# A change to a kernel

A Trainium2 kernel in raw Bass. Each change is traced through the code before it is run; then its result is given, and at the end why.

## The inputs

From the reference program:

~~~python
D_MODEL = 1024
BATCH = 1
SEQ = 256
DEPTH = 1
HEAD_DIM = 64
A_GROUPS = 4
A_WIDTH = A_GROUPS * HEAD_DIM
CHUNK = 128
B_HEADS = 6
B_WIDTH = B_HEADS * HEAD_DIM
DIL_PAIRS = ((128, 1), (512, 4), (2048, 16))
C_HEADS_PER_GROUP = 2
C_GROUPS = len(DIL_PAIRS)
C_HEADS = C_GROUPS * C_HEADS_PER_GROUP
C_WIDTH = C_HEADS * HEAD_DIM
C_DILATIONS = tuple(d for (w, d) in DIL_PAIRS for _ in range(C_HEADS_PER_GROUP))
N_OFFSETS = DIL_PAIRS[0][0] // DIL_PAIRS[0][1] + 1
MIX_WIDTH = A_WIDTH + B_WIDTH + C_WIDTH
IN_WIDTH = 2 * A_WIDTH + 3 * B_WIDTH + 3 * C_WIDTH
Q_BLOCK = 128
D_FF = 2816
CONV_WIDTH = 3
ROPE_THETA = 10000.0
EPS = 1e-6
N_MOD = 6
DEPTH_2 = 2
GRID_W = 64
N_HEADS = 16
N_KV_HEADS = 4
HEAD_DIM_2 = D_MODEL // N_HEADS
GROUP = N_HEADS // N_KV_HEADS
ATTN_QKV = N_HEADS * HEAD_DIM_2 + 2 * N_KV_HEADS * HEAD_DIM_2
GLA_HEADS = 4
GLA_DK = D_MODEL // 2 // GLA_HEADS
GLA_DV = D_MODEL // GLA_HEADS
GLA_QK = GLA_HEADS * GLA_DK
GLA_V = GLA_HEADS * GLA_DV
def setup_inputs(seed=0):
    out = dict(first_inputs(seed))
    for name, value in second_inputs(seed + 1).items():
        if name != "x":
            out[name + "_2"] = value
    return out
def setup_inputs(seed=0):
    import zlib
    import numpy as np
    out = dict(_drawn_inputs(seed))
    spreads = {}
    factors = {'g_sgu': 3.627,
     'conv_b': 2.971,
     'attn_q_norm_2': 8.0,
     'attn_k_norm_2': 6.744,
     'gla_b_gate_2': 3.091,
     'gla_out_norm_2': 3.114}
    for name, (base, spread) in spreads.items():
        noise = np.random.default_rng([zlib.crc32(name.encode()), seed]).standard_normal(out[name].shape)
        drawn = base * np.exp(spread * noise) if base else spread * noise
        out[name] = __import__('jax').numpy.asarray(drawn.astype(out[name].dtype))
    for name, factor in factors.items():
        out[name] = (out[name] * factor).astype(out[name].dtype)
    return out
~~~

## The kernel

This version passes the check below. Parts that the changes do not touch are left out, as marked.

~~~python
from contextlib import ExitStack
import numpy as np
import concourse.bass as bass
from concourse import mybir
ALU = mybir.AluOpType
ACT = mybir.ActivationFunctionType
AX = mybir.AxisListType
F32 = mybir.dt.float32
F32R = mybir.dt.float32r
P = 128
D = 1024
S = 256
KT = D // P
TT = S // P
HD = 64
# ... lines 16 to 23 left out
SP3 = 3 * P
# ... lines 25 to 55 left out
def constants():
# ... lines 57 to 66 left out
    win = []
    for dil in (1, 4, 16):
        for qb, width in ((0, P), (1, S)):
            back = (qb * P + r)[:, None] - np.arange(width)[None, :]
            ok = (back >= 0) & (back % dil == 0) & (back <= 128 * dil)
            win.append(np.where(ok, 0.0, -1e30))
    out["window"] = np.concatenate(win, 1)
# ... lines 74 to 81 left out
    out["head_mean"] = (k // HD == q // HD) / HD
    out["head_pick"] = (r[:, None] // HD == np.arange(2)[None, :]) / HD
    out["after"], out["twice"] = np.tile(k > q, (1, TT)), np.tile(1.0 + (k == q), (1, TT))
    out["scan_fwd"] = np.broadcast_to(t % P != 0, (P, S))
    out["scan_bwd"] = np.broadcast_to(t % P != P - 1, (P, S))
    inv = (f(10000.0) ** (-np.arange(0, HD, 2, dtype=f) / f(HD))).astype(f)
# ... lines 88 to 118 left out
def schedule():
    ada = [("ada", p, q) for p in range(2, 5) for q in range(4)]
    s = [("setup",), ("ada", 1, 0), ("ada", 1, 1), ("turn_x",), ("rows", 1), ("ada", 1, 2), ("ada", 1, 3),
         ("ada", 0, 0), ("root", 0), ("mod", 1), ("gains", 0), ("ada", 0, 1), ("ada", 0, 2), ("normed", 0), ("ada", 0, 3), ("mod", 0),
         ("scaled", 0)]
    extra = {0: [("angles",)], 1: [("rope", 0), ("rope", 1)], 2: [("rope", 2), ("rope", 3)], 3: [("rope", 4), ("rope", 5), ("w_sp",)],
             4: [("win_a", 0), ("win_a", 1), ("rows", 2), ("rows", 3), ("rows", 4)],
             5: [("win_a", 2)],
# ... lines 127 to 133 stand in the diff
                  ("win_d", 2), ("split", 1, 4), ("split", 1, 5), ("split", 1, 6), ("split", 1, 7)]}
    extra[5].append(("mod", 2))
    for n in range(11):
        s.append(("in", n))
        s += [ada.pop(0)] if n > 0 else []
        s += extra.get(n, [])
# ... lines 140 to 195 left out
def build(nc, a, out, known):
    marks, banks, counts, sems = {}, {}, {}, {}
    ctx = ExitStack()
    with ctx:
        def sb(name, shape, dt=F32):
            return ctx.enter_context(nc.sbuf_tensor(name, shape, dt))
# ... lines 202 to 205 left out
        def mark(name, *event, by=1):
            counts[name] = counts.get(name, 0) + by
            assert (name, *event) not in marks, (name, event)
            marks[(name, *event)] = (name, counts[name])
            return sem(name), by
# ... lines 211 to 213 left out
        def at(*event):
            name, value = (event[0], 1) if known is None else known[0][event]
            return sem(name), value
# ... lines 217 to 233 left out
        work = sb("work", [P, 8, S])
# ... lines 235 to 251 left out
        def area(first, n):
            return arena[:, first * S:(first + n) * S].rearrange("p (n s) -> p n s", s=S)
# ... lines 254 to 256 left out
        def evacuated(*job):
            name = "act_read" if known is not None and ("act_read", *job) in known[0] else "dve_read"
            return at(name, *job)
        def take(pe, *job):
            b = ring["set"][ring["n"] % len(ring["set"])]
            ring["n"] += 1
            if b in ring["last"]:
                pe.wait_ge(*evacuated(*ring["last"][b]))
            ring["last"][b] = job
            banks[job] = b
            return psum[b]
# ... lines 268 to 276 stand in the diff
        b_sp_b = arena[:, 45 * S:46 * S].rearrange("p (m s) -> p m s", m=2)
        def stick(h):
            if h < 4:
                return arena[:, 21 * S + h * SP3:21 * S + (h + 1) * SP3]
            return work[:, 6 * (h - 4):6 * (h - 4) + 2, :].rearrange("p n s -> p (n s)")[:, 0:SP3]
        def win_p(h):
            return arena[:, 36 * S + h * SP3:36 * S + (h + 1) * SP3]
        def win_pt(h):
            return arena[:, 27 * S + h * SP3:27 * S + (h + 1) * SP3]
        ff_g, ff_v, ff_s = area(0, 2), area(2, 2), area(4, 2)
        aq, ak, v2 = area(6, 8), area(14, 2), area(16, 2)
        att_p = area(22, 8).rearrange("p (b q) s -> p b q s", b=4)
        att_pt = area(30, 8).rearrange("p (b q) s -> p b q s", b=4)
        squares_g, spare, k_sq = area(22, 8), area(46, 2), area(20, 2)
        qx, q_sq, turned = area(38, 4), area(42, 2), area(44, 2)
        k_x, k_rms = area(18, 2), area(0, 2)
        gq, gk, gr, z_t = area(6, 4), area(10, 4), area(22, 8), area(30, 1)
        gv = arena[:, 14 * S:22 * S].rearrange("p (t c) -> p t c", t=TT)
        qe = area(31, 8).rearrange("p (h n) s -> p h n s", n=2)
        ke = area(39, 8).rearrange("p (h n) s -> p h n s", n=2)
        pair = area(0, 4).rearrange("p (b t) s -> p b t s", b=2)
        gla_sq, mid = work[:, 4:8, :], small[:, 0:4].rearrange("p (n t) -> p n t", n=2)
        g_last = ada[:, 1, :]
        w_gate = ada[96:128, 0, :].rearrange("p (n e) -> p n e", n=2)
        x_rows = work[:, :, :].rearrange("p n s -> p (n s)").rearrange("p (t c) -> p t c", t=TT)
# ... lines 302 to 311 left out
        block = ctx.enter_context(nc.Block())
        @block.sync
        def _(sp):
# ... lines 315 to 318 left out
            def sources(key):
# ... lines 320 to 333 left out
                if kind == "qkv":
# ... lines 335 to 338 left out
                    return [(P * j + HD * e, column_chunk(w, c0 + S * e + HD * j, HD)) for j in range(2) for e in range(2)], KT
# ... lines 340 to 347 left out
            def load_rows(j):
                at_row = 0
                for name, n in ROWS[j].items():
                    if name in ("q_norm", "k_norm"):
                        g = a[f"attn_{name}_2"]
                        for e in range(2):
                            sp.dma_start(rows[at_row:at_row + 1, j, e * HD:(e + 1) * HD], g)\
# ... lines 355 to 381 left out
            for n, key in enumerate(STREAM):
# ... lines 383 to 391 left out
                if key[0] == "wo":
                    w = a["attn_w_o_2"][0][:, key[1] * S:(key[1] + 1) * S]
                    w = w.rearrange("(t e j p) c -> t e p j c", t=2, e=2, j=4)
                    for t, e in ((0, 0), (0, 1), (1, 0), (1, 1)):
                        event = (n,) if (t, e) == (1, 1) else (n, "part", t, e)
                        sp.dma_start(wview(raw, slot, KT)[HD * e:HD * e + HD, 4 * t:4 * t + 4, :], w[t, e])\
# ... lines 398 to 401 left out
                    dst = wview(raw, slot, kt)[:, :, c0:c0 + src.shape[2]]
                    event = (n,) if j == len(parts) - 1 else (n, "part", j)
                    sp.dma_start(dst, src).then_inc(*mark(f"raw_landed{slot}", *event, by=16))
            for t in range(TT):
                for half in range(2):
                    r = slice(512 * half, 512 * half + 512)
                    sp.wait_ge(*at("y_rows", t, half))
# ... lines 409 to 418 stand in the diff
            def weights_upto(n):
                while done["hi"] <= min(n, len(SPLITS) - 1):
                    m = done["hi"]
                    r = LOAD_OF[SPLITS[m]]
                    act.wait_ge(*landed(r))
                    if m >= SPLIT_SLOTS:
                        act.wait_ge(*at("chunk_used", m - SPLIT_SLOTS))
                    act.activation(halved(w_hi, m % SPLIT_SLOTS, SPLITS[m]), halved(raw, r % RAW_SLOTS, SPLITS[m]),
                                   ACT.Copy).then_inc(*mark("w_hi", m))
# ... lines 428 to 430 left out
            def high(idx, k, src, func=ACT.Copy, **kw):
# ... lines 432 to 437 left out
            def unscaled(i):
                for k in range(KT):
                    act.wait_ge(*at("x_new", X_OF_NORM[i], k))
                    high(SET_OF_NORM[i], k, x_t[:, k, :], ACT.Identity, scale=norm_gain(i)[:, k:k + 1])
            def squares(i, n):
                for k in (2 * n, 2 * n + 1):
                    act.wait_ge(*at("x_new", X_OF_NORM.get(i, i), k))
                    if i == 3:
                        act.activation(squares_g[:, k, :], x_t[:, k, :], ACT.Square, scale=col("g_final", k))\
                            .then_inc(*mark("square", i, k))
                    else:
                        act.activation(work[:, k, :], x_t[:, k, :], ACT.Square).then_inc(*mark("square", i, k))
            def sums():
                act.wait_ge(*at("job", "sum", 2))
                act.activation(rstd[:, :], bank("sum", 2)[:, 0:S], ACT.Ln, scale=1.0 / D, bias=cst("eps"))\
                    .then_inc(*mark("log_first", 0))
                act.wait_ge(*at("log_first", 0))
                act.activation(spare[:, 0, :], rstd[:, :], ACT.Exp, scale=-1.0).then_inc(*mark("first_squared", 0))
                act.wait_ge(*at("dve_read", "sum", 2))
                act.activation(spare[:, 0, :], spare[:, 1, :], ACT.Ln, scale=1.0 / D, bias=cst("eps"))\
                    .then_inc(*mark("log_second", 0))
                act.wait_ge(*at("log_both", 0))
                act.activation(rstd_x[:, :], spare[:, 1, :], ACT.Exp, scale=-0.5).then_inc(*mark("rstd_both", 3))
                act.activation(rstd[:, :], rstd[:, :], ACT.Exp, scale=-0.5).then_inc(*mark("first_rstd", 0))
            def total(i):
                act.wait_ge(*at("job", "sum", i))
                dst = rstd
                act.activation(dst[:, :], bank("sum", i)[:, 0:S], ACT.Sqrt, scale=1.0 / D, bias=cst("eps"))\
                    .then_inc(*mark("act_read", "sum", i))
            def copy(job, dst, func=ACT.Copy, **kw):
                act.wait_ge(*at("job", *job))
                act.activation(dst, bank(*job)[:, 0:S], func, **kw).then_inc(*mark("act_read", *job))
# ... lines 470 to 476 left out
            def ada_sums(p, q):
                if q == 3:
# ... lines 479 to 481 left out
                    act.activation(ada[:, p % 2, 0:512], bank("ada", p)[:, :], ACT.Copy).then_inc(*mark("act_read", "ada", p))
            def turn_x():
                for j in range(4):
                    act.wait_ge(*at("job", "x", j))
                    act.activation(x_t[:, 2 * j:2 * j + 2, :], bank("x", j)[:, :].rearrange("p (k s) -> p k s", k=2),
                                   ACT.Copy).then_inc(*mark("act_read", "x", j))
                    for k in (2 * j, 2 * j + 1):
                        same(("x_new", 0, k), ("act_read", "x", j))
# ... lines 490 to 493 left out
            def root(i):
                if i == 0:
                    act.wait_ge(*at("x_new", 0, KT - 1))
                for k in range(KT):
                    act.wait_ge(*at("x_new", i, k))
                    act.activation(work[:, k, :], x_t[:, k, :], ACT.Square).then_inc(*mark("square", i, k))
                copy(("sum", i), rstd[:, :], ACT.Sqrt, scale=1.0 / D, bias=cst("eps"))
# ... lines 501 to 508 left out
            def take_in(n):
                ahead(("in", n))
                for m in range(2):
                    job = ("in", n, m)
                    t = 2 * n + m
                    if n < 3:
                        copy(job, cqk[:, t, :], scale=0.125 if t < 3 else 1.0)
                    elif n == IN_U:
                        act.wait_ge(*at("job", "w_sp", 0))
                        copy(job, u_t[:, m, :], ACT.Gelu_apprx_tanh)
# ... lines 519 to 530 stand in the diff
                        copy(job, vals[:, m, (n - 8) * S:(n - 7) * S])
            def v_norm():
                act.wait_ge(*at("v_sum", 0))
                act.activation(small[:, 8:16], small[:, 0:8], ACT.Sqrt, scale=1.0 / HD, bias=cst("eps"))\
                    .then_inc(*mark("v_root", 0))
            def stick_a(h):
                act.wait_ge(*at("job", "stick", h))
                if h in (0, 2):
                    act.preload_act_table_set("natural_log_exp_and_others")
                act.activation(stick(h), bank("stick", h)[:, 0:SP3], ACT.Abs).then_inc(*mark("stick_act", h, 0))
                act.wait_ge(*at("stick_act", h, 0))
                act.activation(stick(h), stick(h), ACT.Exp, scale=-1.0).then_inc(*mark("stick_act", h, 1))
                act.wait_ge(*at("stick_act", h, 1))
                act.activation(stick(h), stick(h), ACT.Ln, bias=cst("one")).then_inc(*mark("stick_act", h, 2))
            def stick_b(h):
                act.wait_ge(*at("stick_tail", h))
                act.activation(stick(h), bank("stick", h)[:, 0:SP3], ACT.Exp).then_inc(*mark("act_read", "stick", h))
            def win_a(h):
                act.wait_ge(*at("win_max", h))
                for q in range(TT):
                    pr = win_p(h)[:, 0:P] if q == 0 else win_p(h)[:, P:SP3]
                    act.activation(pr, pr, ACT.Exp, bias=small[:, 32 + 2 * h + q:33 + 2 * h + q],
                                   accum_out=small[:, 48 + 2 * h + q:49 + 2 * h + q]).then_inc(*mark("win_exp", h, q))
            def win_b():
                act.wait_ge(*at("win_rel", 0))
                act.activation(small[:, 64:76], small[:, 64:76], ACT.Exp).then_inc(*mark("win_factor", 0))
            def win_c(h):
                act.wait_ge(*at("job", "win_t", h))
                act.activation(win_pt(h), bank("win_t", h)[:, 0:SP3], ACT.Copy).then_inc(*mark("act_read", "win_t", h))
# ... lines 560 to 565 left out
            def ff_up(i):
                ahead(("gate", i))
                for f in range(2):
# ... lines 569 to 571 left out
                    act.activation(ff_g[:, f, :], bank("gate", i, f)[:, 0:S], ACT.Identity,
                                   scale=col("conv_w2", 2 * i + f), bias=col("conv_b", 2 * i + f))\
                        .then_inc(*mark("ff_newest", "gate", i, f))
                ahead(("val", i))
                for f in range(2):
# ... lines 577 to 579 left out
                    act.activation(ff_v[:, f, :], bank("val", i, f)[:, 0:S], ACT.Identity,
                                   scale=col("conv_w2", 22 + 2 * i + f), bias=col("conv_b", 22 + 2 * i + f))\
# ... lines 582 to 584 left out
                for f in range(2):
# ... lines 586 to 588 left out
                    act.activation(a_hi[:, 2 * (i % 2) + f, :], ff_v[:, f, :], ACT.Copy)\
# ... lines 590 to 595 left out
            def q_a(t):
# ... lines 597 to 601 left out
                act.activation(qx[:, t % 4, :], bank(*job)[:, 0:S], ACT.Identity, scale=small[:, 120:121])\
# ... lines 603 to 605 left out
                act.activation(q_sq[:, t % 2, :], bank(*job)[:, 0:S], ACT.Square).then_inc(*mark("act_read", *job))
# ... lines 607 to 609 left out
            def k_b(t):
                act.wait_ge(*at("job", "k_mean", t))
                act.activation(k_rms[:, t, :], bank("k_mean", t)[:, 0:S], ACT.Ln, bias=cst("eps"))\
                    .then_inc(*mark("act_read", "k_mean", t))
                act.wait_ge(*at("act_read", "k_mean", t))
                act.activation(k_rms[:, t, :], k_rms[:, t, :], ACT.Exp, scale=-0.5).then_inc(*mark("k_rstd", t))
# ... lines 616 to 619 left out
            def q_scale(c):
# ... lines 621 to 624 left out
                act.activation(f, f, ACT.Exp, scale=-0.5).then_inc(*mark("q_factor", c))
            def att_a(t):
# ... lines 627 to 629 left out
                for n in range(2):
                    for q in range(TT):
                        j = TT * n + q
                        act.activation(att_p[:, 2 * (t % 2) + n, q, :], bank("att", t, n)[:, q * S:(q + 1) * S], ACT.Exp,
                                       scale=q_mean[:, q, 2 * t + n:2 * t + n + 1], bias=pair_small(t, 1)[:, j:j + 1],
                                       accum_out=pair_small(t, 2)[:, j:j + 1])\
                            .then_inc(*(mark("act_read", "att", t, n) if q else mark("att_exp", t, n)))
            def att_b(t):
                for n in range(2):
# ... lines 639 to 641 left out
                    act.activation(att_pt[:, 2 * (t % 2) + n, :, :],
                                   bank("att_t", t, n)[:, :].rearrange("p (k s) -> p k s", k=TT), ACT.Copy)\
                        .then_inc(*mark("act_read", "att_t", t, n))
# ... lines 645 to 675 left out
            def gate(h):
# ... lines 677 to 685 left out
                act.activation(work[:, 0:2, :], work[:, 0:2, :], ACT.Exp, scale=-1.0).then_inc(*mark("gate_exp", h))
                act.wait_ge(*at("gate_exp", h))
                act.activation(work[:, 0:2, :], work[:, 0:2, :], ACT.Ln, bias=cst("one")).then_inc(*mark("gate_ln", h))
                act.wait_ge(*at("gate_sum", h, 1))
                act.activation(mid[:, :, :] if h == 0 else small[:, 4 * h:4 * h + 4].rearrange("p (n t) -> p n t", n=2),
                               work[:, 4:6, HD - 1::P], ACT.Exp, scale=1.0 / 16).then_inc(*mark("gate_mid", h))
                act.wait_ge(*at("gate_rel", h))
                act.activation(qe[:, h, :, :], work[:, 6:8, :], ACT.Exp, scale=1.0 / 16).then_inc(*mark("decay", h, 0))
                act.activation(ke[:, h, :, :], work[:, 6:8, :], ACT.Exp, scale=-1.0 / 16).then_inc(*mark("decay", h, 1))
            def mix(h):
# ... lines 696 to 698 left out
                act.activation(pair[:, h % 2, :, :], bank("pair_fwd", h)[:, :].rearrange("p (t s) -> p t s", t=TT),
                               ACT.Copy).then_inc(*mark("act_read", "pair_fwd", h))
# ... lines 701 to 707 left out
            def head_root(h):
                act.wait_ge(*at("job", "gla_sum", h))
                act.activation(work[:, h, :], bank("gla_sum", h)[:, 0:S], ACT.Sqrt, scale=1.0 / S, bias=cst("eps"))\
                    .then_inc(*mark("act_read", "gla_sum", h))
            def finish():
                for half in range(2):
                    for t in range(TT):
                        act.wait_ge(*at("job", "turned", t, half))
                        act.activation(work[:, 4 * t + 2 * half:4 * t + 2 * half + 2, :],
                                       bank("turned", t, half)[:, :].rearrange("p (n s) -> p n s", n=2), ACT.Square,
                                       accum_out=small[:, 64 + 2 * half + t:65 + 2 * half + t])\
                            .then_inc(*mark("last_square", t, half))
# ... lines 720 to 734 left out
        def _(dve):
# ... lines 736 to 776 left out
            def sums():
# ... lines 778 to 781 left out
                dve.tensor_tensor(spare[:, 1, :], spare[:, 0, :], rstd[:, :], ALU.add).then_inc(*mark("log_both", 0))
            def total(i):
                dve.wait_ge(*at("act_read", "sum", i))
# ... lines 785 to 802 left out
            def angles():
# ... lines 804 to 813 left out
                dve.tensor_scalar(angle[:, 5, :], angle[:, 5, :], -MAGIC, None, ALU.add).then_inc(*mark("reduce", 3))
                for j, part in enumerate(TWO_PI):
                    dve.wait_ge(*at("reduce", 3 + j))
                    dve.scalar_tensor_tensor(out=angle[:, 4, :], in0=angle[:, 5, :], scalar=-part,
                                             in1=angle[:, 4, :], op0=ALU.mult, op1=ALU.add)\
# ... lines 819 to 825 left out
                dve.tensor_scalar(angle[:, 3, :], angle[:, 3, :], -1.0, float(np.pi / 2), ALU.mult, ALU.add)\
# ... lines 827 to 833 left out
            def modulation(p):
                dve.wait_ge(*at("job", "mod", p))
                dve.wait_ge(*at("cols", 1))
                dve.tensor_tensor(mod[:, KT * p:KT * p + KT].rearrange("p (h b) -> p b h", h=2),
                                  bank("mod", p)[:, 0:KT].rearrange("p (b h) -> p b h", h=2),
                                  col("b_ada", KT * p, KT).rearrange("p (h b) -> p b h", h=2),
                                  ALU.add).then_inc(*mark("dve_read", "mod", p))
            def gains(n):
                if n == 0:
                    dve.wait_ge(*at("dve_read", "mod", 1))
                    dve.scalar_tensor_tensor(out=gain[:, 0, :], in0=mod[:, 8:16], scalar=1.0, in1=col("g_mix", 0, KT),
                                             op0=ALU.add, op1=ALU.mult).then_inc(*mark("gains", 0))
                elif n == 1:
                    dve.wait_ge(*at("dve_read", "mod", 2))
                    dve.tensor_scalar(gain[:, 2, :], mod[:, 16:24], 1.0, None, ALU.add).then_inc(*mark("gains", 1))
                elif n == 2:
                    dve.wait_ge(*at("dve_read", "mod", 4))
                    dve.scalar_tensor_tensor(out=gain[:, 1, :], in0=mod[:, 32:40], scalar=1.0,
                                             in1=col("g_ffn", 0, KT), op0=ALU.add, op1=ALU.mult)\
                        .then_inc(*mark("gains", 2))
                else:
                    dve.wait_ge(*at("dve_read", "mod", 5))
                    dve.tensor_scalar(gain[:, 3, :], mod[:, 40:48], 1.0, None, ALU.add).then_inc(*mark("gains", 3))
                    dve.wait_ge(*at("gains", 3))
            def root(i):
                dve.wait_ge(*at("act_read", "sum", i))
# ... lines 860 to 869 left out
            def scaled(i):
# ... lines 871 to 873 left out
                for k in range(KT + 1):
                    if k < KT and i > 0:
                        normed(i, k)
                    if k > 0:
                        m = 24 * i + k - 1
                        dve.wait_ge(*at("high", SET_OF_NORM[i], k - 1))
                        dve.scalar_tensor_tensor(out=h_lo[:, k - 1, :], in0=y_t[:, k - 1, :], scalar=mod[:, m:m + 1],
                                                 in1=h_hi[:, k - 1, :].bitcast(F32), op0=ALU.add, op1=ALU.subtract)\
                            .then_inc(*mark("low", SET_OF_NORM[i], k - 1))
            def rope(t):
                dve.wait_ge(*at("job", "rope", t))
                dve.wait_ge(*at("sine", 1))
                if t == 0:
                    dve.wait_ge(*at("square", 0, KT - 1))
                    dve.wait_ge(*at("job", "sum", 0))
                else:
                    dve.wait_ge(*at("roped", t - 1, 2))
                dve.tensor_tensor(work[:, 0, :], cqk[:, t, :], angle[:, 1, :], ALU.mult).then_inc(*mark("roped", t, 0))
# ... lines 892 to 906 stand in the diff
                dve.tensor_tensor(sq, v_tok, v_tok, ALU.mult).then_inc(*mark("v_square", 0))
                dve.wait_ge(*at("v_square", 0))
                dve.tensor_reduce(small[:, 0:8], sq.rearrange("p t (g c) -> p (t g) c", c=HD), AX.X, ALU.add)\
                    .then_inc(*mark("v_sum", 0))
                dve.wait_ge(*at("v_root", 0))
                dve.reciprocal(small[:, 8:16], small[:, 8:16]).then_inc(*mark("v_rstd", 0))
                dve.wait_ge(*at("v_rstd", 0))
                dve.tensor_tensor(v_nrm.rearrange("p t (g c) -> p (t g) c", c=HD),
                                  v_tok.rearrange("p t (g c) -> p (t g) c", c=HD),
                                  small[:, 8:16].rearrange("p (n o) -> p n o", o=1).broadcast_to([P, 8, HD]), ALU.mult)\
                    .then_inc(*mark("v_normed", 0))
            def gate_mix():
                dve.wait_ge(*at("b_sp_landed", 3))
                for m in range(2):
                    dve.wait_ge(*at("job", "gated", m))
                    if m == 0:
                        dve.wait_ge(*at("low", 0, KT - 1))
                        dve.wait_ge(*at("act_read", "in", IN_U, 1))
                    dve.scalar_tensor_tensor(out=blocks3(work[:, 4 + m, :]), in0=blocks3(bank("gated", m)[:, 0:S]),
                                             scalar=col("g_sgu", m),
                                             in1=b_sp_b[:, m:m + 1, :].broadcast_to([P, TT, P]),
                                             op0=ALU.mult, op1=ALU.add).then_inc(*mark("dve_read", "gated", m))
                    dve.wait_ge(*at("dve_read", "gated", m))
                    dve.tensor_tensor(y_t[:, m, :], work[:, 4 + m, :], u_t[:, m, :], ALU.mult)\
# ... lines 931 to 935 left out
            def stick_a(h):
                dve.wait_ge(*at("stick_act", h, 2))
                dve.scalar_tensor_tensor(out=stick(h), in0=bank("stick", h)[:, 0:SP3], scalar=0.0, in1=stick(h),
                                         op0=ALU.max, op1=ALU.add).then_inc(*mark("stick_soft", h))
                dve.wait_ge(*at("stick_soft", h))
                dve.tensor_tensor(diag(stick(h)), diag(stick(h)), before(), ALU.mult).then_inc(*mark("stick_masked", h))
            def stick_b(h):
                dve.wait_ge(*at("act_read", "stick", h))
                dve.scalar_tensor_tensor(out=diag(stick(h)), in0=diag(stick(h)), scalar=1.0, in1=before(),
                                         op0=ALU.min, op1=ALU.mult).then_inc(*mark("stick_weight", h))
            def stick_c(m):
                dve.wait_ge(*at("job", "stick_o", m))
                dve.tensor_copy(y_t[:, 2 + m, :], bank("stick_o", m)[:, 0:S]).then_inc(*mark("dve_read", "stick_o", m))
                same(("full", 1, 2 + m), ("dve_read", "stick_o", m))
            def win_a(h):
                dve.wait_ge(*at("job", "win", h))
                o = CONST_AT["window"][0] + (h // 2) * SP3
                dve.tensor_tensor(win_p(h), bank("win", h)[:, 0:SP3], const[:, o:o + SP3], ALU.add)\
                    .then_inc(*mark("dve_read", "win", h))
                dve.wait_ge(*at("dve_read", "win", h))
                dve.tensor_reduce(small[:, 16 + 2 * h:17 + 2 * h], win_p(h)[:, 0:P], AX.X, ALU.max)\
                    .then_inc(*mark("win_red", h, 0))
                dve.tensor_reduce(small[:, 17 + 2 * h:18 + 2 * h], win_p(h)[:, P:SP3], AX.X, ALU.max)\
# ... lines 959 to 962 left out
            def win_b():
# ... lines 964 to 975 left out
                dve.tensor_reduce(tot, tmp.rearrange("p (g x) -> p x g", g=3), AX.X, ALU.add)\
# ... lines 977 to 987 left out
            def win_d(m):
                dve.wait_ge(*at("job", "win_o", m))
                dve.tensor_copy(y_t[:, 5 + m, :], bank("win_o", m)[:, 0:S]).then_inc(*mark("dve_read", "win_o", m))
# ... lines 991 to 1077 left out
            def turn(dst, src, job, event):
# ... lines 1079 to 1085 left out
                dve.tensor_tensor(dst, turned[:, 0, :], turned[:, 1, :], ALU.add).then_inc(*mark(*event))
            def q_b(t):
                dve.wait_ge(*at("job", "axial", t))
                dve.wait_ge(*at("r_eps", 1))
                for j in range(TT):
                    dve.tensor_scalar(q_mean[:, j, 2 * t:2 * t + 2], bank("axial", t)[:, S + 2 * j:S + 2 * j + 2],
                                      r_eps[:, TT + j:TT + j + 1], None, ALU.add).then_inc(*mark("q_mean", t, j))
# ... lines 1093 to 1106 left out
            def att_a(t):
                if t >= 2:
                    dve.wait_ge(*at("act_read", "att", t - 2, 1))
# ... lines 1110 to 1120 left out
            def att_scale(t):
                dve.wait_ge(*at("act_read", "att", t, 1))
# ... lines 1123 to 1156 left out
            def gate(h):
# ... lines 1158 to 1171 left out
                dve.tensor_tensor_scan(work[:, 5, ::-1], cst("scan_bwd")[:, ::-1], work[:, 3, ::-1], 0.0,
                                       ALU.mult, ALU.add).then_inc(*mark("gate_sum", h, 1))
# ... lines 1174 to 1200 left out
            def mix(h):
                dst = pair[:, h % 2, :, :].rearrange("p t s -> p (t s)").rearrange("p (n c) -> p n c", c=P)[:, 0:4:3, :]
                dve.wait_ge(*at("act_read", "pair_fwd", h))
# ... lines 1204 to 1213 left out
            def head_norm(h):
                dve.wait_ge(*at("act_read", "gla_sum", h))
                dve.reciprocal(work[:, h, :], work[:, h, :]).then_inc(*mark("gla_rstd", h))
# ... lines 1217 to 1225 left out
            def finish():
# ... lines 1227 to 1234 left out
                for t in range(TT):
                    for half in range(2):
                        r = slice(512 * half, 512 * half + 512)
                        dve.scalar_tensor_tensor(out=y_rows[:, t, r], in0=bank("turned", t, half)[:, :],
                                                 scalar=small[:, 72 + t:73 + t], in1=g_last[:, r],
                                                 op0=ALU.mult, op1=ALU.mult).then_inc(*mark("y_rows", t, half))
# ... lines 1241 to 1253 left out
        def _(pe):
# ... lines 1255 to 1314 left out
            def turn_rows(j):
# ... lines 1316 to 1318 left out
                pe.transpose(take(pe, "rows", j)[:, 0:n], rows[0:n, j, :], cst("ident")[0:n, 0:n])\
# ... lines 1320 to 1323 left out
            def turn_x():
                pe.wait_ge(*at("x_landed", 0))
                for j in range(4):
                    dst = take(pe, "x", j)
# ... lines 1328 to 1333 left out
            def turn_w_sp():
                pe.wait_ge(*at("w_sp_landed", 0))
                dst = take(pe, "w_sp", 0)
# ... lines 1337 to 1339 left out
            def ada_step(p, q):
# ... lines 1341 to 1350 left out
                for kk in range(2):
                    for half in range(2):
                        g = 32 * (2 * kk + half)
                        ins = pe.matmul(dst[g:g + 32, :], c_rep[:, 2 * q + kk, :], src[:, kk, 512 * half:512 * half + 512],
                                        start=(q == 0), stop=(q == 3), skip_group_check=True)
                ins.then_inc(*mark("ada_added", p, q))
            def modulation(p):
                pe.wait_ge(*at("act_read", "ada", p))
                dst = take(pe, "mod", p)
# ... lines 1360 to 1363 left out
            def root(i):
                dst = take(pe, "sum", i)[:, 0:S]
                for k in range(KT):
                    pe.wait_ge(*at("square", i, k))
                    ins = pe.matmul(dst, cst("ones"), work[:, k, :], start=(k == 0), stop=(k == KT - 1))
# ... lines 1369 to 1371 left out
            def rope(t):
                pe.wait_ge(*at("act_read", "in", t // 2, t % 2))
                pe.matmul(take(pe, "rope", t)[:, 0:S], cst("rope_swap"), cqk[:, t, :], start=True, stop=True)\
                    .then_inc(*mark("job", "rope", t))
            def gate_mix():
                pe.wait_ge(*at("v_normed", 0))
                pe.wait_ge(*at("dve_read", "w_sp", 0))
                for m in range(2):
                    dst = take(pe, "gated", m)
                    for g in range(2):
                        for t in range(TT):
                            f = (2 * m + g) * HD
                            ins = pe.matmul(dst[64 * g:64 * g + 64, t * P:t * P + P], v_nrm[:, t, f:f + HD],
# ... lines 1385 to 1396 stand in the diff
                pe.matmul(dst[:, 0:S], cst("tail"), s[:, 0:S], start=False, stop=False, skip_group_check=True)
# ... lines 1398 to 1424 stand in the diff
                for n in range(3):
                    ins = pe.transpose(dst[:, n * P:(n + 1) * P], win_p(h)[:, n * P:(n + 1) * P], cst("ident"))
# ... lines 1427 to 1436 stand in the diff
                if i == 0:
                    ring["set"] = range(4)
                project_chunk(2, ("gate", i))
                project_chunk(2, ("val", i))
            def mlp_up(layer, i):
                if i == 0:
                    ring["set"] = range(4)
# ... lines 1444 to 1489 left out
            def sums():
                dst = take(pe, "sum", 2)
                for i, src in ((2, work), (3, squares_g)):
                    pe.wait_ge(*at("tree", i, 2))
                    ins = pe.matmul(dst[:, (i - 2) * S:(i - 1) * S], cst("ones"), src[:, 0, :], start=True, stop=True,
                                    skip_group_check=True)
                ins.then_inc(*mark("job", "sum", 2))
            def total(i):
                pe.wait_ge(*at("tree", i, 2))
                pe.matmul(take(pe, "sum", i)[:, 0:S], cst("ones"), work[:, 0, :], start=True, stop=True)\
                    .then_inc(*mark("job", "sum", i))
            def r_cols(i):
                pe.wait_ge(*(at("rstd_both", 3) if i == 3 else at("rstd", i)))
                dst, src = take(pe, "r_cols", i), (rstd_x if i == 3 else rstd)
# ... lines 1504 to 1507 left out
            def q_b(t):
                dst = take(pe, "axial", t)
                pe.wait_ge(*at("act_read", "qkv", 2 + t // 2, t % 2))
                pe.matmul(dst[:, 0:S], cst("axial_swap"), qx[:, t % 4, :], start=True, stop=True,
                          skip_group_check=True)
# ... lines 1513 to 1524 left out
            def att_a(t):
# ... lines 1526 to 1528 left out
                for n in range(2):
                    half = slice(HD * n, HD * n + HD)
# ... lines 1531 to 1543 left out
            def att_o(t):
                pe.wait_ge(*at("act_read", "att_t", t, 1))
                pe.wait_ge(*at("act_read", "qkv", V_CHUNK, 1))
                dst = take(pe, "att_o", t)
                for n in range(2):
                    g = 2 * (t // 4) + n
                    for k in range(TT):
                        ins = pe.matmul(dst[HD * n:HD * n + HD, 0:S], v2[:, k, g * HD:g * HD + HD],
                                        att_pt[:, 2 * (t % 2) + n, k, :], start=(k == 0), stop=(k == TT - 1),
                                        skip_group_check=True)
# ... lines 1554 to 1580 left out
            def mixed(h):
                pe.wait_ge(*at("paired", h))
                pe.wait_ge(*at("act_read", "gla", 8, 1))
# ... lines 1584 to 1595 left out
            def finish():
                for half in range(2):
                    for t in range(TT):
# ... lines 1599 to 1603 left out
                        ins.then_inc(*mark("job", "turned", t, half))
# ... lines 1605 to 1627 left out
    for _ in range(2):
# ... lines 1629 to 1635 left out
~~~

## The check

Each version is built for the chip and then run in the instruction-level simulator with its race detector on. The run must end, and the outputs must be finite and agree with the reference within bounds. A version can fail by a data race, a semaphore race, a deadlock, NaN or inf, wrong values, a read of memory that it has not written, or a refusal by the build. The simulator fills memory that was never written with NaN and refuses most reads of bytes that still belong to an earlier tile.

## Change 1, to the kernel above

~~~diff
--- before.py
+++ after.py
@@ -127,7 +127,7 @@
              6: [("win_a", 3), ("stick_a", 0), ("stick_a", 1)],
              7: [("win_a", 4), ("v_norm",), ("stick_b", 0), ("stick_b", 1), ("stick_a", 2)],
              8: [("win_a", 5), ("stick_a", 3), ("stick_b", 2)],
-             9: [("win_b",), ("stick_a", 4), ("gate_mix",), ("stick_b", 3), ("stick_a", 5)],
+             9: [("win_b",), ("stick_b", 3), ("gate_mix",), ("stick_a", 4), ("stick_a", 5)],
              10: [("stick_b", 4), ("stick_b", 5), ("win_c", 0), ("win_c", 1), ("split", 1, 0), ("split", 1, 1),
                   ("stick_c", 0), ("win_c", 2), ("win_c", 3), ("win_d", 0), ("stick_c", 1), ("split", 1, 2),
                   ("win_c", 4), ("win_c", 5), ("win_d", 1), ("split", 1, 3), ("stick_c", 2), ("mod", 3),
@@ -268,9 +268,9 @@
         def bank(*job):
             return psum[0 if known is None else known[1][job]]
         u_t, v_tok, v_nrm = area(0, 2), area(2, 2), area(4, 2)
-        bqz, bk_t = area(6, 6), area(12, 3)
+        bq_t, bk_t = area(6, 3), area(12, 3)
         vals = arena[:, 15 * S:21 * S].rearrange("p (t c) -> p t c", t=TT)
-        cqk, cqz, ck_t = area(21, 6), area(27, 6), area(33, 3)
+        cqk, cq_t, ck_t = area(21, 6), area(27, 3), area(33, 3)
         w_sp_r = arena[:, 0:2 * S].rearrange("p (g s) -> p g s", g=4)
         w_sp_t = arena[:, 46 * S:48 * S].rearrange("p (g s) -> p g s", g=4)
         angle = area(38, 6)
@@ -409,10 +409,6 @@
                     sp.dma_start(out[0, t * P:(t + 1) * P, r], y_rows[:, t, r])\
                         .then_inc(*mark("out_landed", t, half, by=16))
             sp.wait_ge(*at("out_landed", TT - 1, 1))
-        @block.gpsimd
-        def _(pool):
-            pool.memset(bqz, 0.0).then_inc(*mark("zeroed", 0))
-            pool.memset(cqz, 0.0).then_inc(*mark("zeroed", 1))
         @block.scalar
         def _(act):
             done = {"hi": 0}
@@ -519,12 +515,7 @@
                     elif n == IN_V:
                         copy(job, v_tok[:, m, :], ACT.Gelu_apprx_tanh)
                     elif n < 6 and t - 6 < 3:
-                        act.wait_ge(*at("job", *job))
-                        act.wait_ge(*at("zeroed", 0))
-                        act.activation(bqz[0:64, 2 * (t - 6), :], bank(*job)[0:64, 0:S], ACT.Copy, scale=0.125)\
-                            .then_inc(*mark("b_q", t - 6))
-                        act.activation(bqz[64:128, 2 * (t - 6) + 1, :], bank(*job)[64:128, 0:S], ACT.Copy,
-                                       scale=0.125).then_inc(*mark("act_read", *job))
+                        copy(job, bq_t[:, t - 6, :], scale=0.125)
                     elif n < 6:
                         copy(job, bk_t[:, t - 9, :])
                     else:
@@ -892,15 +883,8 @@
                 dve.tensor_tensor(work[:, 1, :], bank("rope", t)[:, 0:S], angle[:, 0, :], ALU.mult)\
                     .then_inc(*mark("dve_read", "rope", t))
                 dve.wait_ge(*at("dve_read", "rope", t))
-                if t < 3:
-                    dve.wait_ge(*at("zeroed", 1))
-                    dve.tensor_tensor(cqz[0:64, 2 * t, :], work[0:64, 0, :], work[0:64, 1, :], ALU.add)\
-                        .then_inc(*mark("roped", t, 1))
-                    dve.tensor_tensor(cqz[64:128, 2 * t + 1, :], work[64:128, 0, :], work[64:128, 1, :], ALU.add)\
-                        .then_inc(*mark("roped", t, 2))
-                else:
-                    dve.tensor_tensor(ck_t[:, t - 3, :], work[:, 0, :], work[:, 1, :], ALU.add)\
-                        .then_inc(*mark("roped", t, 2))
+                dst = cq_t[:, t, :] if t < 3 else ck_t[:, t - 3, :]
+                dve.tensor_tensor(dst, work[:, 0, :], work[:, 1, :], ALU.add).then_inc(*mark("roped", t, 2))
             def v_norm():
                 dve.wait_ge(*at("act_read", "in", IN_V, 1))
                 sq = work[:, 2:4, :]
@@ -1385,12 +1369,18 @@
                                             w_sp_t[:, 2 * m + g, :], start=True, stop=True, skip_group_check=True)
                     ins.then_inc(*mark("job", "gated", m))
             def stick_a(h):
+                if h % 2:
+                    return
                 pe.wait_ge(*at("act_read", "in", 5, 1))
-                dst = take(pe, "stick", h)
-                k = bk_t[:, h // 2, :]
-                pe.matmul(dst[:, 0:S], k[:, 0:P], bqz[:, h, :], start=True, stop=False, skip_group_check=True)
-                pe.matmul(dst[:, S:SP3], k[:, P:S], bqz[:, h, P:S], start=False, stop=False, skip_group_check=True)\
-                    .then_inc(*mark("job", "stick", h))
+                dst = [take(pe, "stick", h + e) for e in range(2)]
+                k, q = bk_t[:, h // 2, :], bq_t[:, h // 2, :]
+                for e in range(2):
+                    half = slice(HD * e, HD * e + HD)
+                    pe.matmul(dst[e][:, 0:S], k[half, 0:P], q[half, :], start=True, stop=False, skip_group_check=True)
+                for e in range(2):
+                    half = slice(HD * e, HD * e + HD)
+                    pe.matmul(dst[e][:, S:SP3], k[half, P:S], q[half, P:S], start=False, stop=False, skip_group_check=True)\
+                        .then_inc(*mark("job", "stick", h + e))
             def stick_b(h):
                 pe.wait_ge(*at("stick_masked", h))
                 s, dst = stick(h), bank("stick", h)
@@ -1398,27 +1388,33 @@
                 pe.matmul(dst[:, P:S], cst("tail_all"), s[:, S:SP3], start=False, stop=False, skip_group_check=True)
                 pe.matmul(dst[:, S:SP3], cst("tail"), s[:, S:SP3], start=False, stop=True, skip_group_check=True)\
                     .then_inc(*mark("stick_tail", h))
-            def values_out(dst, h, column, prob):
-                o = 64 * (h % 2)
-                pe.matmul(dst[o:o + 64, 0:S], vals[:, 0, column:column + HD], prob[:, 0:S], start=True, stop=False,
-                          skip_group_check=True)
-                return pe.matmul(dst[o:o + 64, P:S], vals[:, 1, column:column + HD], prob[:, S:SP3], start=False,
-                                 stop=True, skip_group_check=True)
+            def values_out(dst, m, column, probs):
+                for t in range(TT):
+                    for e in range(2):
+                        c = column + (2 * m + e) * HD
+                        prob = probs[e][:, 0:S] if t == 0 else probs[e][:, S:SP3]
+                        ins = pe.matmul(dst[HD * e:HD * e + HD, t * P:S], vals[:, t, c:c + HD], prob, start=(t == 0),
+                                        stop=(t == 1), skip_group_check=True)
+                return ins
             def stick_c(m):
                 dst = take(pe, "stick_o", m)
-                for h in (2 * m, 2 * m + 1):
-                    pe.wait_ge(*at("stick_weight", h))
-                    pe.wait_ge(*at("act_read", "in", 10, 1))
-                    ins = values_out(dst, h, h * HD, stick(h))
-                ins.then_inc(*mark("job", "stick_o", m))
+                pe.wait_ge(*at("stick_weight", 2 * m + 1))
+                pe.wait_ge(*at("act_read", "in", 10, 1))
+                values_out(dst, m, 0, (stick(2 * m), stick(2 * m + 1))).then_inc(*mark("job", "stick_o", m))
             def win_a(h):
+                if h % 2:
+                    return
                 if h == 0:
                     pe.wait_ge(*at("roped", 5, 2))
-                dst = take(pe, "win", h)
-                pe.matmul(dst[:, 0:P], cqz[:, h, 0:P], ck_t[:, h // 2, 0:P], start=True, stop=True,
-                          skip_group_check=True)
-                pe.matmul(dst[:, P:SP3], cqz[:, h, P:S], ck_t[:, h // 2, :], start=True, stop=True,
-                          skip_group_check=True).then_inc(*mark("job", "win", h))
+                dst = [take(pe, "win", h + e) for e in range(2)]
+                k, q = ck_t[:, h // 2, :], cq_t[:, h // 2, :]
+                for e in range(2):
+                    half = slice(HD * e, HD * e + HD)
+                    pe.matmul(dst[e][:, P:SP3], q[half, P:S], k[half, :], start=True, stop=True, skip_group_check=True)
+                for e in range(2):
+                    half = slice(HD * e, HD * e + HD)
+                    pe.matmul(dst[e][:, 0:P], q[half, 0:P], k[half, 0:P], start=True, stop=True, skip_group_check=True)\
+                        .then_inc(*mark("job", "win", h + e))
             def win_c(h):
                 pe.wait_ge(*at("win_scaled", h, 1))
                 dst = take(pe, "win_t", h)
@@ -1427,10 +1423,8 @@
                 ins.then_inc(*mark("job", "win_t", h))
             def win_d(m):
                 dst = take(pe, "win_o", m)
-                for h in (2 * m, 2 * m + 1):
-                    pe.wait_ge(*at("act_read", "win_t", h))
-                    ins = values_out(dst, h, 6 * HD + h * HD, win_pt(h))
-                ins.then_inc(*mark("job", "win_o", m))
+                pe.wait_ge(*at("act_read", "win_t", 2 * m + 1))
+                values_out(dst, m, 6 * HD, (win_pt(2 * m), win_pt(2 * m + 1))).then_inc(*mark("job", "win_o", m))
             def project(kind, n):
                 project_chunk(USES[kind], (kind, n))
             def ff_up(i):
~~~

### Trace

1. Hunks in diff order.
   - Schedule slot 9: `stick_b 3` moves ahead of `gate_mix`, and `stick_a 4` moves behind it.
   - Buffers: `bqz` (arena 6..11) becomes `bq_t` (6..8), and `cqz` (27..32) becomes `cq_t` (27..29).
   - gpsimd block: two memsets and the semaphore `zeroed` go.
   - ACT `take_in`: two half writes into `bqz` become one `copy` into `bq_t`, and mark `b_q` goes.
   - DVE `rope`: one add into `cq_t` or `ck_t`, and mark `("roped", t, 1)` goes.
   - PE `stick_a` and `win_a`: only even h acts. It takes two banks and contracts over K=64 halves.
   - PE `values_out`, `stick_c`, `win_d`: the two heads are interleaved by t, with fewer waits.

2. Are the zeros still needed? Old `bqz[:, h, :]` held the head in 64 partitions and zeros in the rest, against the full `bk_t`. New code multiplies `k[half, ...]` by `q[half, ...]` with `half = slice(HD * e, HD * e + HD)`. For h=0, e=1 that is partitions 64..127 of slot 0, which is what `bqz[64:128, 1, :]` held. For h=4, e=1 it is slot 2, head 5. The sums are the same. No unwritten byte is read: `copy(job, bq_t[:, t - 6, :], scale=0.125)` covers t=6,7,8 on all 128 partitions, and `rope` fills `cq_t` for t=0..2. PE waits `("act_read", "in", 5, 1)` and `("roped", 5, 2)`, the last of each.

3. Removed waits: each printed wait on `zeroed` goes with its block, and no printed wait names `("roped", t, 1)` or `b_q`. `rope` chains through `("roped", t - 1, 2)`, which is still marked. Counts are recomputed by `mark`, so two increments per t instead of three do no harm. Whether a left-out line names a removed event cannot be seen.

4. Legality: both operands of each K=64 matmul start at partition 0 or both at 64. The Trainium skill's tensor engine page takes the row tile from the operands' start, legal at 0/32/64/96. The output is 128 partitions by 256 or 128 fp32 columns, within one bank. GpSimd is no longer used for this, and ACT and DVE operands start at partition 0.

5. Two row tiles may overlap in time. Can they write one bank? The PSUM page makes that a collision. In `stick_a`, e=0 writes `dst[0]` from rows 0..63 and e=1 writes `dst[1]` from rows 64..127. The second loop repeats that pairing. Successive takes give different banks, so each bank sees one row tile. `win_a` has the same shape. The next matmuls on the stick banks are full-K `stick_b` ones, after `stick_masked`, which follows the job's completion; a win bank is taken again only after its `dve_read`. Closed.

6. Written bits: `stick_a` opens with start=True over columns 0:S, which clears the whole bank. `S:SP3` with start=False then finds clear bits and overwrites. Interleaving touches another bank between them. `win_a` writes P:SP3 first with start=True, then 0:P with start=True. The clear removes bits, not data, and nothing accumulates later, so the reversed order is harmless. The increment is on each bank's last matmul, and matmuls complete in program order, so job h covers both writes.

7. `values_out`, m=0: t=0,e=0 writes partitions 0..63 columns 0..255 with start=True. t=0,e=1 writes 64..127 with start=True. Does the second clear the first's bits before t=1 accumulates? The zero region is the bank times the quadrants written, so e=1 clears quadrants 2 and 3 only. t=1 then adds columns 128..255 with `probs[e][:, S:SP3]`, 128 columns on both sides. Different column tiles may share a bank. Column c = column + (2m+e)*64 equals the old h*HD, also for `6 * HD`. Values agree.

8. Reduced waits: `stick_weight` for 2m+1 is a later count of the same DVE semaphore than 2m, since `stick_b` runs 0,1,2,3,4,5. `act_read win_t 2m+1` follows 2m on ACT. `win_d(0)` comes after `win_c` 2,3, and `win_d(1)` after 4,5. `vals` is covered by the `("act_read", "in", 10, 1)` wait of `stick_c(0)`, earlier on PE than `win_d(0)`. Closed.

9. Can taking two banks early deadlock the ring? The initial `ring["set"]` and the bank source of `ada` are left out. A stick bank is evacuated only after PE's own `stick_b`, so takes between the two must number fewer than the ring size N.
   - Old code, stick 3: in9, in9, stick4, gated0, gated1, so 5 takes. The passing version needs N≥6, or N≥7 if `ada` 4 uses the ring.
   - New, stick 0: stick1, in7, in7, win4, win5, so 5.
   - New, stick 1: 4. Stick 2: stick3, in8, in8, so 3.
   - New, stick 3: in8 x2, in9 x2, so 4, plus possibly ada for 5.
   - New, stick 4: stick5, in10, in10, so 3. Stick 5: 2.

   The maximum of 5 fits any N the old code could have. Had slot 9 kept its order, stick 3 would have seen more takes. The swap removes that.

10. Evacuations by other engines at N=6, numbering win2=0, win3=1, mod2=2, in6=3,4, stick0=5, stick1=6, in7=7,8, win4=9, win5=10, stick2=11, stick3=12, in8=13,14, in9=15,16, gated=17,18, stick4=19, stick5=20.
   - in7a (7) waits `dve_read win 3`, done by DVE in slot 6 from a job issued in slot 5.
   - stick2 and stick3 (11, 12) wait for ACT's `stick_b` 0 and 1, whose tails PE has already issued.
   - in9b (16) waits `dve_read win 5`. DVE does it in slot 8, needing PE steps of slots 7 and 8 only.
   - gated1 (18) waits `act_read stick 3`. ACT does it before `gate_mix`, and PE's tail 3 precedes. ACT's `win_b` before it waits for DVE's `win_rel`, which rests on `win_a 5`.
   - stick4 and stick5 reuse in8 banks.

   A larger N only loosens these. No cycle.

11. SBUF reuse with the earlier jobs: `stick(3)` lies in 25.5S..27S over `cqk`. ACT writes it after job stick 3, and PE issued that after `win_a(0)` waited `("roped", 5, 2)`, so every rope read of `cqk` is over. `win_pt` (27..36) over `cq_t` is written after `win_t` jobs, later on PE than all `win_a` matmuls. `stick(4)` in work 0..1 and `stick(5)` in 6..7 do not meet `gate_mix`'s work 4..5 or `v_norm`'s 2..3. Dropping the memset adds no writer to 6..11.

12. Forecast: no fault stands. The riskiest new access is the pair of banks taken at once, closed by the 5-take bound and by moving `stick_b 3` before `gate_mix`. The row-tile overlap is closed by separate `dst[e]` banks. Remaining risk sits in left-out lines. The version should pass.

Verdict before the run: it passes the check (chance of passing: 88 in 100).

### Result

The version passed the check. It also gave the right result on a Trainium2 chip.

## Why change 1 passed

A near version deadlocked:

~~~text
DeadlockException: Deadlock detected!
simulate(): machine quiescent with 44 timeline(s) still parked — deadlock:
  core 0 I-12537: parked on SemWait { wait: SyncWait { sync_type: semaphore, id: 96, ant_name: Some("barrier_Pool_Activation_PE_DVE_SP_gather"), wait_mode: sem_ge_imm, wait_value: Some(4), wait_reg: None }, receive_overhead_ns: 8 }
  core 0 I-139: parked on SemWait { wait: SyncWait { sync_type: semaphore, id: 107, ant_name: Some("ada_added"), wait_mode: sem_ge_imm, wait_value: Some(18), wait_reg: None }, receive_overhead_ns: 0 }
[cut]
~~~

From that version to this one:

~~~diff
--- before.py
+++ after.py
@@ -128,5 +128,5 @@
              7: [("win_a", 4), ("v_norm",), ("stick_b", 0), ("stick_b", 1), ("stick_a", 2)],
              8: [("win_a", 5), ("stick_a", 3), ("stick_b", 2)],
-             9: [("win_b",), ("stick_a", 4), ("gate_mix",), ("stick_b", 3), ("stick_a", 5)],
+             9: [("win_b",), ("stick_b", 3), ("gate_mix",), ("stick_a", 4), ("stick_a", 5)],
              10: [("stick_b", 4), ("stick_b", 5), ("win_c", 0), ("win_c", 1), ("split", 1, 0), ("split", 1, 1),
                   ("stick_c", 0), ("win_c", 2), ("win_c", 3), ("win_d", 0), ("stick_c", 1), ("split", 1, 2),
~~~

The tightest place is the PSUM ring. In this version `stick_a` on PE does `dst = [take(pe, "stick", h + e) for e in range(2)]`, so a pair's banks are held from the even head on. A stick bank is freed only by ACT's `mark("act_read", "stick", h)`, which waits for `stick_tail` from PE's own `stick_b`. PE must therefore reach `stick_b(h)` before its takes come round to that bank.

In the near version, stick 3's bank is followed by two takes for in 8, two for in 9, stick 4, stick 5, gated 0 and gated 1. That makes eight before `("stick_b", 3)`. The PSUM page of the Trainium skill gives 8 banks, so the eighth take at the latest returns to stick 3's bank. `pe.wait_ge(*evacuated(*ring["last"][b]))` then waits for work that stands behind it on PE.

The line `9: [("win_b",), ("stick_b", 3), ("gate_mix",), ("stick_a", 4), ("stick_a", 5)]` leaves four such takes, plus possibly one for `ada`.

The message fits. It shows a wait for `ada_added` at 18. Eight ada steps precede the loop and slots 1 to 10 add one each, so 18 belongs to slot 10, which PE never reached. PE would be parked at a take in `stick_a(4)` or `gate_mix`, depending on the ring size, which is left out; its entry is not among those printed. The rule comes from `take` and the bank count.

The trace in hindsight. The forecast was right. Step 9 decided it. Its counts recount to 5, 4, 3, 4 (5 with `ada`), 3 and 2, against the old code's 5. Its remark that the old order would give stick 3 "more takes" is correct: the number is 8, and the near version's deadlock bears it out.

Step 3 is wrong in "two increments per t instead of three": that holds for t below 3 only, and t from 3 to 5 already had two.

Steps 9 and 10 rested on the left-out initial ring set, handled by a lower bound of 6 from the old code. Step 3 left open whether unseen lines name removed events, and the build and run settle that. The chip's right result supports the row-tile pairing of step 5.

To carry over. When a change makes one step take several ring banks early, count the takes on the same engine between each bank's take and the step that lets it be evacuated. That count must stay below the ring size, and reordering the schedule can restore it.
